# A change to a kernel

A Trainium2 kernel in raw Bass. Each change is traced through the code before it is run; then its result is given, and at the end why.

## The inputs

From the reference program:

~~~python
D_MODEL = 1024
BATCH = 1
SEQ = 256
DEPTH = 1
D_MIX = D_MODEL
D_POOL = D_MIX // 2
POOL_WINDOWS = (2, 4, 8, 16)
N_POOL_GROUPS = len(POOL_WINDOWS)
POOL_GROUP = D_POOL // N_POOL_GROUPS
D_ATTN = D_MIX - D_POOL
HEAD_DIM = 64
N_HEADS = D_ATTN // HEAD_DIM
DILATED_PATTERNS = ((128, 1), (512, 4), (2048, 16))
Q_BLOCK = 128
N_EXPERTS = 32
TOP_K = 4
D_EXPERT = D_MODEL
SWIGLU_LIMIT = 7.0
SWIGLU_ALPHA = 1.702
EPS = 1e-5
NEG_INF = -1e30
kernel_name = 'hybrid_pool_dilated_attn_moe'
_drawn_inputs = setup_inputs
def setup_inputs(seed: int = 0) -> dict:
    key = jax.random.key(seed)
    ks = jax.random.split(key, 14)
    f32 = jnp.float32
    d_in = D_POOL + 3 * D_ATTN
    nrm = lambda k, shape, scale: jax.random.normal(k, shape, f32) * scale
    return {
        'x': nrm(ks[0], (BATCH, SEQ, D_MODEL), 1.0),
        'g_mix': 1.0 + nrm(ks[1], (DEPTH, D_MODEL), 0.02),
        'w_in': nrm(ks[2], (DEPTH, D_MODEL, d_in), D_MODEL ** -0.5),
        'w_pool': nrm(ks[3], (DEPTH, N_POOL_GROUPS, POOL_GROUP, POOL_GROUP), POOL_GROUP ** -0.5),
        'pool_scale': 1.0 + nrm(ks[4], (DEPTH, D_POOL), 0.02),
        'w_out': nrm(ks[5], (DEPTH, D_MIX, D_MODEL), D_MIX ** -0.5),
        'g_ffn': 1.0 + nrm(ks[6], (DEPTH, D_MODEL), 0.02),
        'w_router': nrm(ks[7], (DEPTH, D_MODEL, N_EXPERTS), D_MODEL ** -0.5),
        'b_router': nrm(ks[8], (DEPTH, N_EXPERTS), 0.01),
        'w_gu': nrm(ks[9], (DEPTH, N_EXPERTS, D_MODEL, 2 * D_EXPERT), D_MODEL ** -0.5),
        'b_gu': nrm(ks[10], (DEPTH, N_EXPERTS, 2 * D_EXPERT), 0.01),
        'w_down': nrm(ks[11], (DEPTH, N_EXPERTS, D_EXPERT, D_MODEL), D_EXPERT ** -0.5),
        'b_down': nrm(ks[12], (DEPTH, N_EXPERTS, D_MODEL), 0.01),
        'g_final': 1.0 + nrm(ks[13], (D_MODEL,), 0.02),
    }
def setup_inputs(seed=0):
    import zlib
    import numpy as np
    out = dict(_drawn_inputs(seed))
    spreads = {}
    factors = {'b_gu': 8.0, 'b_down': 8.0, 'g_final': 2.745}
    for name, (base, spread) in spreads.items():
        noise = np.random.default_rng([zlib.crc32(name.encode()), seed]).standard_normal(out[name].shape)
        drawn = base * np.exp(spread * noise) if base else spread * noise
        out[name] = __import__('jax').numpy.asarray(drawn.astype(out[name].dtype))
    for name, factor in factors.items():
        out[name] = (out[name] * factor).astype(out[name].dtype)
    return out
~~~

## The kernel

This version passes the check below. Parts that the changes do not touch are left out, as marked.

~~~python
from contextlib import ExitStack
import concourse.bass as bass
import numpy as np
from concourse import mybir
F32 = mybir.dt.float32
F32R = mybir.dt.float32r
I32 = mybir.dt.int32
U32 = mybir.dt.uint32
ALU = mybir.AluOpType
ACT = mybir.ActivationFunctionType
AX = mybir.AxisListType
P = 128
T, D = 256, 1024
TT = T // P
DC = D // P
DP = 512
DA = 512
H, HD = 8, 64
WINDOWS = (2, 4, 8, 16)
PATTERNS = ((128, 1), (512, 4), (2048, 16))
E, K, FE = 32, 4, 1024
LIMIT, ALPHA, EPS = 7.0, 1.702, 1e-5
NEG = -1e30
SLOTS = 64
PAD = 16
N_IN = DP + 3 * DA
UW = 2048
RAW = 8
PLACE = (2, 3, 6, 7, 0, 1, 4, 5)
HALF = N_IN // 2
GU_U, DN_U = 4, 2
EARLY = RAW - GU_U
ITER_U = 2 * (GU_U + DN_U)
PRE_U = GU_U
PAIRS = E // 2
_AT, _n = {}, 0
for _name, _w in (("ident", P), ("earlier", P), ("ones", P), ("slots", SLOTS), ("experts", E),
                  ("limits", 4), ("lncount0", P), ("lncount1", 2 * P), ("invcount", 4 * PAD)):
    _AT[_name] = (_n, _n + _w)
    _n += _w
N_CONST = _n
def constants():
    c = np.zeros((P, N_CONST), np.float32)
    def put(name, a):
        lo, hi = _AT[name]
        c[:a.shape[0], lo:hi] = a
    r = np.arange(P)
    put("ident", np.eye(P))
    put("earlier", r[:, None] < r[None, :])
    put("ones", np.ones((P, P)))
    put("slots", np.tile(np.arange(SLOTS) + 1, (P, 1)))
    put("experts", np.tile(np.arange(E), (P, 1)))
    put("limits", np.tile([SLOTS, 2 * SLOTS, 3 * SLOTS, T], (P, 1)))
    diff = np.arange(T)[:, None] - np.arange(T)[None, :]
    seen = sum(((diff >= 0) & (diff % d == 0) & (diff // d <= w // d)).astype(np.float32) for w, d in PATTERNS)
    lncount = np.where(seen > 0, np.log(np.maximum(seen, 1)), NEG)
    put("lncount0", lncount[:P, :P])
    put("lncount1", lncount[P:])
    put("invcount", np.tile(np.concatenate([1.0 / np.minimum(np.arange(PAD) + 1.0, w) for w in WINDOWS]), (P, 1)))
    return c
def hybrid_layer(nc, x, g_mix, w_in, w_pool, pool_scale, w_out, g_ffn, w_router, b_router,
                 w_gu, b_gu, w_down, b_down, g_final, consts, out):
    KB = 1024
    with ExitStack() as ctx:
        def sem(name):
            return ctx.enter_context(nc.semaphore(name))
        base = (nc.sbuf_base + 31) // 32 * 32
        arena_bytes = 207 * KB + 768
        ctx.enter_context(nc.sbuf_tensor("arena", [P, arena_bytes // 4], F32))
        def at(name, shape, dt, off):
            size = 4
            for s in shape[1:]:
                size *= s
            assert off + size <= arena_bytes, (name, off, size)
            return nc.alloc_sbuf_tensor_at(name, shape, dt, offset=base + off)
        W = PAD + T
        raw = at("raw", [P, RAW, 2, UW], F32, 0)
        acc = at("acc", [P, TT, D], F32, 160 * KB)
        xT = at("xT", [P, DC, 2, SLOTS], F32, 136 * KB)
        gu = at("gu", [P, FE], F32, 140 * KB)
        gate = at("gate", [P, DC, SLOTS], F32, 144 * KB)
        lin = at("lin", [P, DC, SLOTS], F32, 146 * KB)
        sig = at("sig", [P, DC, SLOTS], F32, 148 * KB)
        actT = at("actT", [P, 2, DC, SLOTS], F32, 150 * KB)
        biased = at("biased", [P, DC, 2, SLOTS], F32, 154 * KB)
        dispT = at("dispT", [P, 2, TT, P], F32, 158 * KB)
        bdown = at("bdown", [P, 512], F32, 182 * KB)
        combT = at("combT", [P, TT, P], F32, 195 * KB + 256)
        ysc = at("ysc", [P, 2, 512], F32, 176 * KB)
        biasT = at("biasT", [P, 2 * DC, E], F32, 180 * KB)
        comb2 = at("comb2", [P, TT, P], F32, 182 * KB)
        h2 = at("h2", [P, TT, D], F32, 184 * KB)
        disp = at("disp", [P, TT, 2, SLOTS], F32, 192 * KB + 256)
        gated = at("gated", [P, TT, 2, 2, SLOTS], F32, 193 * KB + 256)
        gfin = at("gfin", [P, D], F32, 128 * KB)
        outs = at("outs", [P, TT, D], F32, 168 * KB)
        junk3 = [at(f"junk3{t}", [P, D], F32, (184 + 4 * t) * KB) for t in range(TT)]
        win = at("win", [P, 2, DC, HALF], F32, 0)
        winl = at("winl", [P, 2, DC, HALF], F32R, 0)
        winh = at("winh", [P, 2, DC, HALF], F32R, 64 * KB)
        wout = at("wout", [P, DC, D], F32, 128 * KB)
        woutl = at("woutl", [P, DC, D], F32R, 128 * KB)
        wouth = at("wouth", [P, DC, D], F32R, 64 * KB)
        hTh = at("hTh", [P, DC, T], F32R, 168 * KB)
        hTl = at("hTl", [P, DC, T], F32R, 176 * KB)
# ... lines 106 to 128 left out
        def small(name, shape, dt=F32):
            size = 4
            for s in shape[1:]:
                size *= s
            top[0] += (size + 31) // 32 * 32
            return at(name, shape, dt, top[0] - (size + 31) // 32 * 32)
# ... lines 135 to 162 left out
        most = small("most", [P, 1])
        over = small("over", [P, 4])
        nover = small("nover", [P, 1])
        further = small("further", [P, 1], I32)
# ... lines 167 to 169 left out
        ps = ctx.enter_context(nc.psum_tensor("ps", [P, 8, 512], F32))
        GU = (0, 2)
        Y = (4, 5)
        M = (6, 7)
        def c_(name, rows=P):
            lo, hi = _AT[name]
            return cst[0:rows, lo:hi]
        def bc(ap, *dims):
            return ap.broadcast_to(list(dims))
# ... lines 179 to 187 left out
        gT_loaded, gfin_loaded = sem("gT_loaded"), sem("gfin_loaded")
# ... lines 189 to 214 left out
        bgu_zeroed, bdown_zeroed = sem("bgu_zeroed"), sem("bdown_zeroed")
        unit_used = sem("unit_used")
        bias_turned, biasT_ready, bias_added = sem("bias_turned"), sem("biasT_ready"), sem("bias_added")
        gu_copied, outputs_ready = sem("gu_copied"), sem("outputs_ready")
        gu_turned, gate_clipped, up_clipped = sem("gu_turned"), sem("gate_clipped"), sem("up_clipped")
        sig_done, gsig_done, act_ready = sem("sig_done"), sem("gsig_done"), sem("act_ready")
        first_disp, disp_ready, gated_ready, gathered, xT_ready = (
            sem("first_disp"), sem("disp_ready"), sem("gated_ready"), sem("gathered"), sem("xT_ready"))
        pair_copied, disp_turned, dispT_ready = sem("pair_copied"), sem("disp_turned"), sem("dispT_ready")
        scattered, added, pair_taken = sem("scattered"), sem("added"), sem("pair_taken")
        def pair_of(i):
            return i % PAIRS
        def unit(j, half, k):
            n = half * ITER_U + PRE_U + k
            return n % RAW, (j * (2 * ITER_U // RAW) + (n // RAW + 1)) * 16
        def buffer(half, k):
            return (half * ITER_U + PRE_U + k) % RAW
        block = ctx.enter_context(nc.Block())
        @block.sync
        def _(sp):
            sp.dma_start(cst[:, 0:P], consts[:, 0:P]).then_inc(ident_loaded, 16)
            for t in range(TT):
                sp.dma_start(acc[:, t, :], x[0, t * P:(t + 1) * P, :]).then_inc(x_loaded[t], 16)
            for h in range(2):
                for c in range(DC):
                    sp.dma_start(win[:, h, c, :], w_in[0, c * P:(c + 1) * P, h * HALF:(h + 1) * HALF]).then_inc(
                        win_loaded[h][c], 16)
                    if h == 0 and c == 1:
                        sp.dma_start(cst[:, P:N_CONST], consts[:, P:N_CONST]).then_inc(const_loaded, 16)
            sp.dma_start(wrt[:], w_router[0].rearrange("(c p) e -> p c e", p=P)).then_inc(router_loaded, 16)
            sp.dma_start(brt[:], b_router.broadcast_to([P, E])).then_inc(router_loaded, 16)
            sp.dma_start(gT[:].rearrange("p (k r) -> p k r", r=2),
                         g_ffn.rearrange("a (k p r) -> p (a k) r", p=P, r=2)).then_inc(gT_loaded, 16)
            for b in range(DC // 2):
                sp.dma_start(wout[:, 2 * b:2 * b + 2, :], w_out[0, 2 * b * P:2 * (b + 1) * P, :].rearrange(
                    "(c p) n -> p c n", p=P)).then_inc(wout_loaded[b], 16)
            def load(e, first, s):
                dst = raw[:, PLACE[s]].rearrange("p r n -> p (r n)")
                if first < GU_U:
                    src = w_gu[0, bass.ds(e, 1), 2 * first * P:2 * (first + 1) * P, :].rearrange(
                        "a (p r) n -> p (a r n)", r=2)
                else:
                    u = first - GU_U
                    src = w_down[0, bass.ds(e, 1), 4 * u * P:4 * (u + 1) * P, :].rearrange(
                        "a (p r) n -> p (a r n)", r=4)
                sp.dma_start(dst, src).then_inc(raw_loaded[s], 16)
            sp.wait_ge(u_summed, 1)
            sp.dma_start(wpool[:], w_pool[0].rearrange("g c d -> c g d")).then_inc(wpool_loaded, 16)
            sp.wait_ge(win_used, 1)
            for c in range(GU_U):
                load(0, c, c)
            sp.wait_ge(ypool_done, 1)
            load(1, 0, 4)
            sp.wait_ge(probs_turned, 6)
            load(1, 1, 5)
            sp.wait_ge(half_projected, 1)
            load(1, 2, 6)
            sp.wait_ge(projected, 3)
            load(1, 3, 7)
            sp.dma_start(bgu[0:E, :], b_gu[0]).then_inc(bgu_loaded, 16)
            sp.wait_ge(logits, 2)
            sp.dma_start(gfin[:], g_final.rearrange("(a n) -> a n", a=1).broadcast_to([P, D])).then_inc(gfin_loaded, 16)
            sp.wait_ge(rounds_ready, 1)
            last_two = sp.snap(sp.value_load(further[0:1, 0:1], min_val=0, max_val=T // SLOTS - 1) * (PAIRS // 2) + (PAIRS // 2 - 1))
            def iteration(j, half, last):
                i = j * 2 + half
                a = pair_of(i) * 2
                nxt = pair_of(i + 1) * 2
                for k in range(EARLY, ITER_U + (0 if last else EARLY)):
                    if last and k in range(GU_U + DN_U, 2 * GU_U + DN_U):
                        continue
                    at_ = k - (GU_U if last and k >= 2 * GU_U + DN_U else 0)
                    sp.wait_ge(unit_used, i * ITER_U + PRE_U + at_ - RAW + 1)
                    s = buffer(half, at_)
                    if k < GU_U + DN_U:
                        load(a, k, s)
                    elif k < 2 * GU_U + DN_U:
                        load(nxt, k - GU_U - DN_U, s)
                    elif k < ITER_U:
                        load(a + 1, k - GU_U - DN_U, s)
                    else:
                        load(nxt + 1, k - ITER_U, s)
            sp.wait_ge(bdown_zeroed, 1)
            for h in range(2):
                sp.dma_start(bdown[h * SLOTS:h * SLOTS + E, :], b_down[0, :, h * 512:(h + 1) * 512]).then_inc(bdown_loaded, 16)
            with sp.Fori(0, last_two) as j:
                iteration(j, 0, False)
                iteration(j, 1, False)
            iteration(last_two, 0, False)
            iteration(last_two, 1, True)
            for t in (1, 0):
                sp.wait_ge(out_ready[t], 1)
                sp.dma_start(out[0, t * P:(t + 1) * P, :], outs[:, t, :]).then_inc(stored, 16)
            sp.wait_ge(stored, 16 * TT)
        @block.gpsimd
        def _(pool):
            steps = [0]
            def link(ins):
                steps[0] += 1
                ins.then_inc(pool_step, 1)
                pool.wait_ge(pool_step, steps[0])
            pool.memset(vau[:, :, :, HD:HD + 1], 1.0).then_inc(pads_ready, 1)
            pool.wait_ge(rsb_turned, 1)
            pool.memset(uT[:, :, 0:PAD], 0.0).then_inc(pads_ready, 1)
            pool.wait_ge(const_loaded, 16)
            pool.wait_ge(u_ready, 1)
            pool.wait_ge(pads_ready, 2)
            link(pool.tensor_tensor(wsA[:, :, 1:W], uT[:, :, 1:W], uT[:, :, 0:W - 1], ALU.add))
            link(pool.tensor_tensor(wsB[:, 1:4, 3:W], wsA[:, 1:4, 3:W], wsA[:, 1:4, 1:W - 2], ALU.add))
            link(pool.tensor_tensor(wsA[:, 2:4, 7:W], wsB[:, 2:4, 7:W], wsB[:, 2:4, 3:W - 4], ALU.add))
            pool.tensor_tensor(wsB[:, 3:4, 15:W], wsA[:, 3:4, 15:W], wsA[:, 3:4, 7:W - 8], ALU.add).then_inc(windows_summed, 1)
            pool.wait_ge(windows_summed, 1)
            for g, w in enumerate(WINDOWS):
                ins = pool.tensor_tensor(pooled[:, g, 0:PAD], (wsA, wsB)[g % 2][:, g, PAD:2 * PAD],
                                         c_("invcount")[:, g * PAD:(g + 1) * PAD], ALU.mult)
            link(ins)
            pool.wait_ge(means_ready, 1)
            pool.tensor_tensor(pooled[:], pooled[:], uT[:, :, PAD:W], ALU.subtract).then_inc(pooled_ready, 1)
            pool.wait_ge(projected, 3)
            pool.memset(comb2[:], 0.0).then_inc(comb2_zeroed, 1)
            pool.wait_ge(comb2_zeroed, 1)
            pool.memset(bgu[E:2 * E, :], 0.0).then_inc(bgu_zeroed, 1)
            pool.wait_ge(bgu_zeroed, 1)
            pool.memset(bgu[2 * E:P, :], 0.0).then_inc(bgu_zeroed, 1)
            pool.wait_ge(bgu_zeroed, 2)
            pool.wait_ge(comb_turned, 1)
            pool.memset(bdown[:], 0.0).then_inc(bdown_zeroed, 1)
            pool.wait_ge(rounds_ready, 1)
            last_pair = pool.snap(pool.value_load(further[0:1, 0:1], min_val=0, max_val=T // SLOTS - 1) * PAIRS + (PAIRS - 1))
            pool.wait_ge(gfin_loaded, 16)
            pool.wait_ge(added, last_pair * 4 + 2 + TT)
            pool.tensor_tensor(outs[:, 0, :], acc[:, 0, :], gfin[:], ALU.mult).then_inc(out_weighted, 1)
        @block.scalar
        def _(act):
            act.dma_start(vecs[0:DC, :], g_mix.rearrange("a (c p) -> (a c) p", p=P)).then_inc(vec_loaded, 16)
            act.dma_start(vecs[DC:DC + 4, :], pool_scale.rearrange("a (c p) -> (a c) p", p=P)).then_inc(vec_loaded, 16)
            act.dma_start(vecs[DC + 4:2 * DC + 4, :], g_ffn.rearrange("a (c p) -> (a c) p", p=P)).then_inc(vec_loaded, 16)
            act.wait_ge(ident_loaded, 16)
            act.activation(scrap[:, 0:1], c_("ident")[:, 0:1], ACT.Sqrt)
            def win_part(h, c):
                act.wait_ge(win_loaded[h][c], 16)
                act.activation(winh[:, h, c, :], win[:, h, c, :], ACT.Copy).then_inc(win_high[h], 1)
            def turned_high(b):
                act.wait_ge(x_turned, b + 1)
                for c in (2 * b, 2 * b + 1):
                    ins = act.activation(hTh[:, c, :], ps[:, b, (c % 2) * T:(c % 2 + 1) * T], ACT.Copy,
                                         scale=vecT[:, c:c + 1])
                ins.then_inc(hTh_ready, 1)
# ... lines 363 to 385 left out
            def wout_part(c):
                if c % 2 == 0:
                    act.wait_ge(wout_loaded[c // 2], 16)
                act.activation(wouth[:, c, :], wout[:, c, :], ACT.Copy).then_inc(wout_high, 1)
            act.wait_ge(u_summed, 1)
            for c in range(DC):
                wout_part(c)
            def exps(tile, sm):
                act.wait_ge(max_ready, tile + 1)
                for s in range(H):
                    ins = act.activation(sm[:, s, :], sm[:, s, :], ACT.Exp, bias=nmx[:, tile, s:s + 1])
                ins.then_inc(exp_done, 1)
# ... lines 398 to 422 left out
            def root(t):
                act.wait_ge(inv_ready, t + 2)
                act.activation(rs[:, t:t + 1], inv[:, t:t + 1], ACT.Sqrt).then_inc(rstd_ready, 1)
                act.wait_ge(rstd_ready, t + 2)
                act.activation(h2[:, t, :], acc[:, t, :], ACT.Copy, scale=rs[:, t:t + 1]).then_inc(scaled, 1)
            def copy_turned(count, t, c, n, bank):
                act.wait_ge(h2_turned, count)
                act.activation(h2T[:, c:c + n, t * P:(t + 1) * P], ps[:, bank, 0:n * P].rearrange("p (c t) -> p c t", c=n),
                               ACT.Copy).then_inc(h2T_act, 1)
# ... lines 432 to 448 left out
            act.activation(scrap[:, 4:5], c_("ident")[:, 0:1], ACT.Sigmoid)
            def gu_copy(e, half, used):
                act.wait_ge(unit_used, used)
                if not (isinstance(e, int) and e == 0):
                    act.wait_ge(gu_turned, e)
                act.activation(gu[:], ps[:, GU[half]:GU[half] + 2, :].rearrange("p a b -> p (a b)"),
                               ACT.Copy).then_inc(gu_copied, 1)
            def sigmoid(e):
                act.wait_ge(gate_clipped, e + 1)
                act.activation(sig[:], gate[:], ACT.Sigmoid, scale=ALPHA).then_inc(sig_done, 1)
            def y_copy(i, half, used):
                act.wait_ge(unit_used, used)
                if not isinstance(i, int):
                    act.wait_ge(scattered, i * 4)
                act.activation(ysc[:, half, :], ps[:, Y[half], :], ACT.Copy).then_inc(outputs_ready, 1)
            gu_copy(0, 0, PRE_U)
            act.wait_ge(rounds_ready, 1)
            last_pair = act.snap(act.value_load(further[0:1, 0:1], min_val=0, max_val=T // SLOTS - 1) * PAIRS + (PAIRS - 1))
            sigmoid(0)
            def used(i, k):
                return i * ITER_U + (PRE_U + k)
            def iteration(i, last):
                gu_copy(i * 2 + 1, 1, used(i, GU_U))
                sigmoid(i * 2 + 1)
                y_copy(i, 0, used(i, 6))
                if not last:
                    gu_copy(i * 2 + 2, 0, used(i, 10))
                    sigmoid(i * 2 + 2)
                    y_copy(i, 1, used(i, 12))
                else:
                    act.activation(scrap[:, 5:6], c_("ones")[:, 0:1], ACT.Sqrt)
                    act.wait_ge(unit_used, used(i, ITER_U - GU_U))
                    act.activation(ysc[0:SLOTS, 1, :], ps[0:SLOTS, Y[1], :], ACT.Copy).then_inc(outputs_ready, 1)
            iteration(0, False)
            with act.Fori(1, last_pair) as i:
                iteration(i, False)
            iteration(last_pair, True)
            for t in range(TT):
                act.wait_ge(added, last_pair * 4 + 2 + TT + 2 * t)
                act.activation(junk3[t][:], acc[:, t, :], ACT.Square, accum_out=ssq[:, t:t + 1]).then_inc(squares, 1)
            for t in range(TT):
# ... lines 490 to 492 left out
            act.wait_ge(out_weighted, 1)
            act.activation(outs[:, 0, :], outs[:, 0, :], ACT.Copy, scale=rs[:, 0:1]).then_inc(out_ready[0], 1)
        @block.vector
        def _(dve):
            steps = [0]
            def link(ins):
                steps[0] += 1
                ins.then_inc(dve_step, 1)
                dve.wait_ge(dve_step, steps[0])
# ... lines 502 to 504 left out
            def win_rest(h, c):
                dve.wait_ge(win_high[h], c + 1)
                dve.tensor_tensor(winl[:, h, c, :], win[:, h, c, :], winh[:, h, c, :].bitcast(F32),
                                  ALU.subtract).then_inc(win_low[h], 1)
            def turned_low(b):
                dve.wait_ge(hTh_ready, b + 1)
                for c in (2 * b, 2 * b + 1):
                    ins = dve.scalar_tensor_tensor(
                        out=hTl[:, c, :], in0=ps[:, b, (c % 2) * T:(c % 2 + 1) * T], scalar=vecT[:, c:c + 1],
                        in1=hTh[:, c, :].bitcast(F32), op0=ALU.mult, op1=ALU.subtract)
                ins.then_inc(hTl_ready, 1)
# ... lines 516 to 538 left out
            def by_rstd(out_, bank):
                return dve.tensor_tensor(out_, ps[:, bank:bank + 2, :].rearrange("p a (b t) -> p (a b) t", b=2),
                                         bc(rsb[:].rearrange("p (a t) -> p a t", a=1), P, 4, T), ALU.mult)
            dve.wait_ge(rsb_ready, 1)
            dve.wait_ge(u_summed, 1)
            by_rstd(uT[:, :, PAD:W], 4).then_inc(u_ready, 1)
            def wout_rest(c):
                dve.wait_ge(wout_high, c + 1)
                dve.tensor_tensor(woutl[:, c, :], wout[:, c, :], wouth[:, c, :].bitcast(F32),
                                  ALU.subtract).then_inc(wout_low, 1)
# ... lines 549 to 554 left out
            def mask_and_max(n, sm, bank, lncount, keys):
                dve.wait_ge(scores, n + 1)
                dve.scalar_tensor_tensor(
                    out=sm[:], in0=ps[:, bank:bank + H * keys // 512, :].rearrange("p a (b k) -> p (a b) k", k=keys),
                    scalar=rsq[:, 1 - n:2 - n], in1=bc(c_(lncount).rearrange("p (a k) -> p a k", a=1), P, H, keys),
                    op0=ALU.mult, op1=ALU.add).then_inc(masked, 1)
                dve.wait_ge(masked, n + 1)
                link(dve.tensor_reduce(mxs[:, n, :], sm[:], AX.X, ALU.max))
                dve.tensor_scalar(nmx[:, n, :], mxs[:, n, :], -1.0, None, ALU.mult).then_inc(max_ready, 1)
            dve.wait_ge(const_loaded, 16)
            mask_and_max(0, sm1, 4, "lncount1", 2 * P)
            mask_and_max(1, sm0, 0, "lncount0", P)
            dve.wait_ge(win_used, 1)
            dve.tensor_scalar(vau[:, 0, :, 0:HD], ps[:, 2, :].rearrange("p (h d) -> p h d", h=H), rs[:, 0:1], None,
                              ALU.mult).then_inc(v_ready, 1)
            for n in (1, 3, 5):
                dve.wait_ge(probs_turned, n + 1)
# ... lines 572 to 595 left out
            def add_mixer(t, lo, hi, count):
                dve.wait_ge(projected, count)
                return dve.tensor_tensor(acc[:, t, lo * 512:hi * 512],
                                         ps[:, 2 * t + lo:2 * t + hi, :].rearrange("p a b -> p (a b)"),
                                         acc[:, t, lo * 512:hi * 512], ALU.add)
            def copy_turned(count, t, c, n, bank):
                dve.wait_ge(h2_turned, count)
                dve.tensor_copy(h2T[:, c:c + n, t * P:(t + 1) * P],
                                ps[:, bank, 0:n * P].rearrange("p (c t) -> p c t", c=n)).then_inc(h2T_dve, 1)
            def inverse_tile(t, count):
                dve.wait_ge(squares, count + 1)
                link(dve.tensor_scalar(inv[:, t:t + 1], ssq[:, t:t + 1], 1.0 / D, EPS, ALU.mult, ALU.add))
                dve.reciprocal(inv[:, t:t + 1], inv[:, t:t + 1]).then_inc(inv_ready, 1)
# ... lines 609 to 627 left out
            def gather_copy(job, count):
                dve.wait_ge(gathered, count)
                dve.tensor_tensor(xT[:, 4 * job:4 * job + 4].rearrange("p c e s -> p c (e s)"),
                                  ps[:, M[job], :].rearrange("p (c s) -> p c s", c=4),
                                  bc(gT[:, 4 * job:4 * job + 4].rearrange("p (c a) -> p c a", a=1), P, 4, P),
                                  ALU.mult).then_inc(xT_ready, 1)
            dve.wait_ge(router_loaded, 32)
            dve.wait_ge(gT_loaded, 16)
# ... lines 636 to 649 left out
            top(1)
            dve.tensor_scalar(nv1[:], v8[:, :, 0], -1.0, None, ALU.mult).then_inc(top_ready, 1)
            first_slots(1, ps[:, 3, 0:E]).then_inc(disp_ready, 1)
            dve.wait_ge(exp4_done, 2)
            link(dve.reciprocal(r4[:], s4[:]))
            link(dve.tensor_tensor(g4[:], e4[:], bc(r4[:].rearrange("p (t a) -> p t a", a=1), P, TT, K), ALU.mult))
            gather_copy(0, 1)
            gather_copy(1, 2)
            dve.wait_ge(ranked, 3)
            link(dve.tensor_reduce(most[:], ps[:, 5, 0:E], AX.X, ALU.max))
            link(dve.tensor_scalar(over[:], c_("limits"), most[:, 0:1], None, ALU.is_lt))
            link(dve.tensor_reduce(nover[:], over[:], AX.X, ALU.add))
            dve.tensor_copy(further[:], nover[:]).then_inc(rounds_ready, 1)
            link(dve.tensor_tensor(weighted[:].rearrange("p t k e -> p (t k) e"),
                                   onehot[:].rearrange("p t k e -> p (t k) e"),
                                   bc(g4[:].rearrange("p t (k a) -> p (t k) a", a=1), P, TT * K, E), ALU.mult))
            link(dve.tensor_reduce(comb[:], weighted[:].rearrange("p t k e -> p t e k"), AX.X, ALU.add))
            dve.wait_ge(comb2_zeroed, 1)
            for h in range(2):
                ins = dve.tensor_copy(comb2[:, :, h * SLOTS:h * SLOTS + E], comb[:])
            ins.then_inc(comb_ready, 1)
            def pair_ranks(e):
                dve.tensor_copy(cpair[:], comb[:, :, bass.ds(e, 2)])
                dve.tensor_copy(rpair[:], rank[:, :, bass.ds(e, 2)]).then_inc(pair_copied, 1)
            def build_gated(count):
                dve.wait_ge(pair_copied, count)
                for t in range(TT):
                    for a in range(2):
                        ins = dve.tensor_scalar(gated[:, t, a, :, :],
                                                bc(c_("slots").rearrange("p (a s) -> p a s", a=1), P, 2, SLOTS),
                                                rpair[:, t, a:a + 1], cpair[:, t, a:a + 1], ALU.is_equal, ALU.mult)
                ins.then_inc(gated_ready, 1)
            def build_disp(e):
                for t in range(TT):
                    mine = rank[:, t, bass.ds(e, 2)].rearrange("p (a b) -> p a b", b=1)
                    ins = dve.tensor_tensor(disp[:, t, :, :],
                                            bc(c_("slots").rearrange("p (a s) -> p a s", a=1), P, 2, SLOTS),
                                            bc(mine, P, 2, SLOTS), ALU.is_equal)
                ins.then_inc(disp_ready, 1)
            def next_round(e, count):
                dve.wait_ge(disp_ready, count)
                dve.wait_ge(pair_copied, count)
                dve.tensor_scalar(rank[:, :, bass.ds(e, 2)], rank[:, :, bass.ds(e, 2)], -float(SLOTS), None,
                                  ALU.add).then_inc(pair_taken, 1)
            dve.wait_ge(comb_ready, 1)
            pair_ranks(0)
            build_gated(1)
            next_round(0, 1)
            dve.wait_ge(rounds_ready, 1)
            last_pair = dve.snap(dve.value_load(further[0:1, 0:1], min_val=0, max_val=T // SLOTS - 1) * PAIRS + (PAIRS - 1))
            dve.wait_ge(comb_turned, 1)
            dve.tensor_copy(combT[:], ps[:, 4, 0:T].rearrange("p (t q) -> p t q", t=TT)).then_inc(combT_ready, 1)
            turned = ps[:, M[0]:M[0] + 2, :].rearrange("p a (m s) -> p (a m) s", s=SLOTS)
            def clip(n, e):
                dve.wait_ge(gu_turned, n + 1)
                dve.tensor_tensor(biased[:].rearrange("p m x s -> p (m x) s"), turned,
                                  bc(biasT[:, :, bass.ds(e, 1)], P, 2 * DC, SLOTS), ALU.add).then_inc(bias_added, 1)
                dve.wait_ge(bias_added, n + 1)
                dve.tensor_scalar(gate[:], biased[:, :, 0, :], LIMIT, None, ALU.min).then_inc(gate_clipped, 1)
                dve.tensor_scalar(lin[:], biased[:, :, 1, :], -LIMIT, LIMIT, ALU.max, ALU.min).then_inc(up_clipped, 1)
            def swiglu(e, half):
                dve.wait_ge(sig_done, e + 1)
                dve.tensor_tensor(sig[:], gate[:], sig[:], ALU.mult).then_inc(gsig_done, 1)
                dve.wait_ge(gsig_done, e + 1)
                dve.scalar_tensor_tensor(out=actT[:, half], in0=lin[:], scalar=1.0, in1=sig[:], op0=ALU.add,
                                         op1=ALU.mult).then_inc(act_ready, 1)
            def add_scattered(i, job):
                dve.wait_ge(scattered, i * 4 - 4 + (job + 1))
                part = acc[:, job // 2, (job % 2) * 512:(job % 2 + 1) * 512]
                dve.tensor_tensor(part, ps[:, M[job % 2], :], part, ALU.add).then_inc(added, 1)
# ... lines 720 to 722 left out
            clip(0, 0)
            def iteration(i, last):
                swiglu(i * 2, 0)
                if not isinstance(i, int):
                    for job in range(4):
                        add_scattered(i, job)
                dve.wait_ge(disp_turned, i + 1)
                dve.tensor_copy(dispT[:].rearrange("p a t q -> p (a t q)"), ps[:, M[0], :]).then_inc(dispT_ready, 1)
                mine = 0 if isinstance(i, int) else dve.snap(pair_of(i) * 2)
                if not last:
                    dve.wait_ge(pair_taken, i + 1)
                    e = 2 if isinstance(i, int) else dve.snap(pair_of(i + 1) * 2)
                    build_disp(e)
                    pair_ranks(e)
                    build_gated(i + 2)
                    next_round(e, i + 2)
                    gather_copy(0, i * 2 + 3)
                    gather_copy(1, i * 2 + 4)
                clip(i * 2 + 1, mine + 1)
                swiglu(i * 2 + 1, 1)
                if not last:
                    clip(i * 2 + 2, e)
# ... lines 745 to 747 left out
            iteration(last_pair, True)
            dve.wait_ge(unit_used, (last_pair + 1) * ITER_U)
            dve.wait_ge(scattered, last_pair * 4)
            dve.tensor_copy(ysc[SLOTS:P, 1, :], ps[SLOTS:P, Y[1], :]).then_inc(outputs_ready, 1)
            for job in range(4):
                dve.wait_ge(scattered, last_pair * 4 + (job + 1))
                part = acc[:, job // 2, (job % 2) * 512:(job % 2 + 1) * 512]
                dve.tensor_tensor(part, ps[:, job, :], part, ALU.add).then_inc(added, 1)
            dve.wait_ge(gfin_loaded, 16)
            inverse_tile(0, 2 * TT + 1)
            dve.wait_ge(added, last_pair * 4 + 4 + TT)
            link(dve.tensor_tensor(outs[:, 1, :], acc[:, 1, :], gfin[:], ALU.mult))
            inverse_tile(1, 2 * TT + 2)
            dve.wait_ge(rstd_ready, 5)
            dve.tensor_scalar(outs[:, 1, :], outs[:, 1, :], rs[:, 1:2], None, ALU.mult).then_inc(out_ready[1], 1)
        @block.tensor
        def _(pe):
            def mm(out_, lhsT, rhs, start=True, stop=True, shared=False):
                return pe.matmul(out_, lhsT, rhs, start=start, stop=stop, skip_group_check=shared)
            pe.wait_ge(ident_loaded, 16)
# ... lines 768 to 841 left out
            def turn_probs(n):
                for j in range(4):
                    src = sm0[:, 4 * (n - 4) + j, :] if n >= 4 else sm1[:, 2 * n + j // 2, (j % 2) * P:(j % 2 + 1) * P]
                    ins = pe.transpose(ps[:, 4 + n % 4, j * P:(j + 1) * P], src, c_("ident"))
                ins.then_inc(probs_turned, 1)
# ... lines 847 to 859 left out
            turn_probs(5)
            def attend(tile, bank):
                for h in range(H):
                    s = (h % 2) * 4 + h // 2
# ... lines 864 to 891 left out
            def turn_chunks(t, chunks, bank):
                for n, c in enumerate(chunks):
                    ins = pe.transpose(ps[:, bank, n * P:(n + 1) * P], acc[:, t, c * P:(c + 1) * P], c_("ident"))
                return ins
            def route(t, chunks):
                for c in chunks:
                    ins = mm(ps[:, t, 0:E], h2T[:, c, t * P:(t + 1) * P], wrt[:, c, :], start=c == 0, stop=c == DC - 1)
                return ins
            def first_gather(t, job):
                for c in range(4 * job, 4 * job + 4):
                    ins = mm(ps[:, M[job], (c % 4) * P:(c % 4 + 1) * P],
                             h2[:, t, :].rearrange("p (k q r) -> p k r q", q=P, r=2)[:, c // 2, c % 2, :],
                             disp[:, t, :, :], start=t == 0 and c % 4 == 0, stop=t == TT - 1, shared=True)
                return ins
# ... lines 906 to 933 left out
            pe.wait_ge(mask_ready, 2)
            mm(ps[:, 3, 0:E], c_("earlier"), mask[:, 1, :], start=False, shared=True).then_inc(ranked, 1)
            mm(ps[:, 5, 0:E], c_("ones"), mask[:, 0, :], stop=False)
            mm(ps[:, 5, 0:E], c_("ones"), mask[:, 1, :], start=False).then_inc(ranked, 1)
            pe.wait_ge(disp_ready, 1)
            pe.wait_ge(scaled, 2)
            first_gather(1, 0).then_inc(gathered, 1)
            first_gather(1, 1).then_inc(gathered, 1)
            def gather(job):
# ... lines 943 to 947 left out
                ins.then_inc(gathered, 1)
            def gu_unit(half, c, s, value):
                r = c % 2
                if r == 0:
                    pe.wait_ge(raw_loaded[s], value)
                for b in range(2):
                    for h in range(2):
                        col = h * FE + b * 512
                        ins = mm(ps[h * SLOTS:(h + 1) * SLOTS, GU[half] + b, :], xT[:, c, half, :],
                                 raw[:, PLACE[s], r, col:col + 512], start=c == 0, stop=c == DC - 1)
                if r == 1:
                    ins.then_inc(unit_used, 1)
            def down_unit(half, u, s, value):
                pe.wait_ge(raw_loaded[s], value)
                for r in range(4):
                    m = 4 * u + r
                    for h in range(2):
                        col = r % 2 * D + h * 512
                        ins = mm(ps[h * SLOTS:(h + 1) * SLOTS, Y[half], :], actT[:, half, m, :],
                                 raw[:, PLACE[s], r // 2, col:col + 512], start=m == 0, stop=m == DC - 1)
                ins.then_inc(unit_used, 1)
            def turn_gu(e):
                pe.wait_ge(gu_copied, e + 1)
                for m in range(DC):
                    ins = pe.transpose(ps[:, M[m // 4], (m % 4) * P:(m % 4 + 1) * P],
                                       gu[:].rearrange("p (u q r) -> p u r q", q=P, r=4)[:, m // 4, m % 4, :], c_("ident"))
                ins.then_inc(gu_turned, 1)
            def scatter(t, biases):
                for h in range(2):
                    rows = slice(h * SLOTS, (h + 1) * SLOTS)
# ... lines 978 to 993 left out
            for m in range(DC):
                for h in range(2):
                    col = 2 * m + h
                    src = bgu[:, h * FE:(h + 1) * FE].rearrange("e (u q r) -> e u r q", q=P, r=4)[:, m // 4, m % 4, :]
                    ins = mm(ps[:, 2, col * E:(col + 1) * E], src, c_("ident")[:, 0:E], start=col == 0,
                             stop=col == 2 * DC - 1, shared=True)
            ins.then_inc(bias_turned, 1)
            turn_gu(0)
            pe.wait_ge(biasT_ready, 1)
            last_two = pe.snap(pe.value_load(further[0:1, 0:1], min_val=0, max_val=T // SLOTS - 1) * (PAIRS // 2) + (PAIRS // 2 - 1))
            def iteration(j, half, last, first=False, biases=False):
                i = j * 2 + half
                for k in range(DC):
                    gu_unit(1, k, *unit(j, half, k // 2))
                    if k == 1:
                        pe.wait_ge(gate_clipped, i * 2 + 1)
                        pe.wait_ge(up_clipped, i * 2 + 1)
                    if k == 1 and not first:
                        pe.wait_ge(outputs_ready, i * 2)
                        if biases:
                            pe.wait_ge(bdown_loaded, 32)
                            pe.wait_ge(combT_ready, 1)
                        scatter(0, biases)
                    if k == 2 and not first:
                        pe.wait_ge(added, i * 4 - 4 + (TT + 2))
                        scatter(1, biases)
                    if k == 3:
                        if not first:
                            pe.wait_ge(added, i * 4 - 4 + (TT + 3))
                        pe.wait_ge(gated_ready, i + 1)
                        for a in range(2):
                            for t in range(TT):
                                ins = pe.transpose(ps[:, M[0], (2 * a + t) * P:(2 * a + t + 1) * P],
                                                   gated[:, t, a, :, :].rearrange("p c s -> p (c s)"), c_("ident"))
                        ins.then_inc(disp_turned, 1)
                pe.wait_ge(act_ready, i * 2 + 1)
                down_unit(0, 0, *unit(j, half, 4))
                if not last:
                    pe.wait_ge(disp_ready, i + 2)
                    pe.wait_ge(dispT_ready, i + 1)
                    gather(0)
                    if not first:
                        pe.wait_ge(added, i * 4 - 4 + (TT + 4))
                    gather(1)
                    pe.wait_ge(xT_ready, i * 2 + 4)
                else:
                    pe.wait_ge(dispT_ready, i + 1)
                    pe.wait_ge(added, i * 4 - 4 + (TT + 4))
                turn_gu(i * 2 + 1)
                down_unit(0, 1, *unit(j, half, 5))
                gap = GU_U if last else 0
                if not last:
                    for k in range(DC):
                        gu_unit(0, k, *unit(j, half, 6 + k // 2))
                pe.wait_ge(act_ready, i * 2 + 2)
                for u in range(DN_U):
                    down_unit(1, u, *unit(j, half, 10 + u - gap))
                    if u == 0 and not last:
                        pe.wait_ge(gate_clipped, i * 2 + 2)
                        pe.wait_ge(up_clipped, i * 2 + 2)
                        turn_gu(i * 2 + 2)
                    if u == 0 and last:
                        pe.wait_ge(outputs_ready, i * 2 + 1)
                        last_scatter(0)
            def last_scatter(a):
                for t in range(TT):
                    for h in range(2):
                        rows = slice(h * SLOTS, (h + 1) * SLOTS)
                        ins = mm(ps[:, 2 * t + h, :], dispT[rows, a, t, :], ysc[rows, a, :], start=a == 0, stop=a == 1)
                        if a == 1:
                            ins.then_inc(scattered, 1)
            iteration(0, 0, False, first=True)
            iteration(0, 1, False)
            with pe.Fori(1, last_two) as j:
                iteration(j, 0, False)
                iteration(j, 1, False)
            iteration(last_two, 0, False, biases=True)
            iteration(last_two, 1, True)
            pe.wait_ge(outputs_ready, last_two * 4 + 5)
            last_scatter(1)
_INS = ["x", "g_mix", "w_in", "w_pool", "pool_scale", "w_out", "g_ffn", "w_router", "b_router",
        "w_gu", "b_gu", "w_down", "b_down", "g_final"]
def kernel(**inputs):
    import concourse.bacc as bacc
    from concourse.bass_utils import run_bass_kernel_spmd
    nc = bacc.Bacc("TRN2", target_bir_lowering=False, num_devices=1)
    arrays, args = {}, []
    for name in _INS + ["consts"]:
        a = np.ascontiguousarray(constants() if name == "consts" else inputs[name])
        arrays[f"in_{name}"] = a
        args.append(nc.dram_tensor(f"in_{name}", a.shape, mybir.dt.from_np(a.dtype), kind="ExternalInput").ap())
    args.append(nc.dram_tensor("out", (1, T, D), F32, kind="ExternalOutput").ap())
# ... lines 1086 to 1089 left out
~~~

## The check

Each version is built for the chip and then run in the instruction-level simulator with its race detector on. The run must end, and the outputs must be finite and agree with the reference within bounds. A version can fail by a data race, a semaphore race, a deadlock, NaN or inf, wrong values, a read of memory that it has not written, or a refusal by the build. The simulator fills memory that was never written with NaN and refuses most reads of bytes that still belong to an earlier tile.

## Change 1, to the kernel above

~~~diff
--- before.py
+++ after.py
@@ -25,17 +25,19 @@
 PAD = 16
 N_IN = DP + 3 * DA
 UW = 2048
-RAW = 8
-PLACE = (2, 3, 6, 7, 0, 1, 4, 5)
+RAW = 9
+PLACE = (2, 3, 6, 7, 0, 1, 4, 5, 8)
 HALF = N_IN // 2
 GU_U, DN_U = 4, 2
 EARLY = RAW - GU_U
 ITER_U = 2 * (GU_U + DN_U)
 PRE_U = GU_U
 PAIRS = E // 2
+ROUND_TRIPLES = (6, 5, 5, 0)
+MORE = sum(ROUND_TRIPLES)
 _AT, _n = {}, 0
 for _name, _w in (("ident", P), ("earlier", P), ("ones", P), ("slots", SLOTS), ("experts", E),
-                  ("limits", 4), ("lncount0", P), ("lncount1", 2 * P), ("invcount", 4 * PAD)):
+                  ("limits", 4), ("triples", 4), ("lncount0", P), ("lncount1", 2 * P), ("invcount", 4 * PAD)):
     _AT[_name] = (_n, _n + _w)
     _n += _w
 N_CONST = _n
@@ -50,6 +52,7 @@
     put("ones", np.ones((P, P)))
     put("slots", np.tile(np.arange(SLOTS) + 1, (P, 1)))
     put("experts", np.tile(np.arange(E), (P, 1)))
+    put("triples", np.tile(ROUND_TRIPLES, (P, 1)))
     put("limits", np.tile([SLOTS, 2 * SLOTS, 3 * SLOTS, T], (P, 1)))
     diff = np.arange(T)[:, None] - np.arange(T)[None, :]
     seen = sum(((diff >= 0) & (diff % d == 0) & (diff // d <= w // d)).astype(np.float32) for w, d in PATTERNS)
@@ -76,8 +79,8 @@
         W = PAD + T
         raw = at("raw", [P, RAW, 2, UW], F32, 0)
         acc = at("acc", [P, TT, D], F32, 160 * KB)
-        xT = at("xT", [P, DC, 2, SLOTS], F32, 136 * KB)
-        gu = at("gu", [P, FE], F32, 140 * KB)
+        xT = at("xT", [P, DC, 2, SLOTS], F32, 168 * KB)
+        gu = at("gu", [P, FE], F32, 172 * KB)
         gate = at("gate", [P, DC, SLOTS], F32, 144 * KB)
         lin = at("lin", [P, DC, SLOTS], F32, 146 * KB)
         sig = at("sig", [P, DC, SLOTS], F32, 148 * KB)
@@ -92,8 +95,8 @@
         h2 = at("h2", [P, TT, D], F32, 184 * KB)
         disp = at("disp", [P, TT, 2, SLOTS], F32, 192 * KB + 256)
         gated = at("gated", [P, TT, 2, 2, SLOTS], F32, 193 * KB + 256)
-        gfin = at("gfin", [P, D], F32, 128 * KB)
-        outs = at("outs", [P, TT, D], F32, 168 * KB)
+        gfin = at("gfin", [P, D], F32, 112 * KB)
+        outs = at("outs", [P, TT, D], F32, 116 * KB)
         junk3 = [at(f"junk3{t}", [P, D], F32, (184 + 4 * t) * KB) for t in range(TT)]
         win = at("win", [P, 2, DC, HALF], F32, 0)
         winl = at("winl", [P, 2, DC, HALF], F32R, 0)
@@ -224,11 +227,14 @@
         scattered, added, pair_taken = sem("scattered"), sem("added"), sem("pair_taken")
         def pair_of(i):
             return i % PAIRS
-        def unit(j, half, k):
-            n = half * ITER_U + PRE_U + k
-            return n % RAW, (j * (2 * ITER_U // RAW) + (n // RAW + 1)) * 16
-        def buffer(half, k):
-            return (half * ITER_U + PRE_U + k) % RAW
+        def unit(j, third, k):
+            if j is None:
+                n = PRE_U + k
+                return n % RAW, (n // RAW + 1) * 16
+            n = ITER_U + PRE_U + third * ITER_U + k
+            return n % RAW, j * (3 * ITER_U // RAW * 16) + (n // RAW + 1) * 16
+        def number(j, third):
+            return 0 if j is None else j * 3 + (third + 1)
         block = ctx.enter_context(nc.Block())
         @block.sync
         def _(sp):
@@ -273,35 +279,40 @@
             load(1, 3, 7)
             sp.dma_start(bgu[0:E, :], b_gu[0]).then_inc(bgu_loaded, 16)
             sp.wait_ge(logits, 2)
-            sp.dma_start(gfin[:], g_final.rearrange("(a n) -> a n", a=1).broadcast_to([P, D])).then_inc(gfin_loaded, 16)
+            load(0, GU_U, RAW - 1)
             sp.wait_ge(rounds_ready, 1)
-            last_two = sp.snap(sp.value_load(further[0:1, 0:1], min_val=0, max_val=T // SLOTS - 1) * (PAIRS // 2) + (PAIRS // 2 - 1))
-            def iteration(j, half, last):
-                i = j * 2 + half
+            triples = sp.snap(sp.value_load(further[0:1, 0:1], min_val=0, max_val=MORE) + 4)
+            def iteration(j, third, last):
+                i = number(j, third)
                 a = pair_of(i) * 2
                 nxt = pair_of(i + 1) * 2
                 for k in range(EARLY, ITER_U + (0 if last else EARLY)):
                     if last and k in range(GU_U + DN_U, 2 * GU_U + DN_U):
                         continue
                     at_ = k - (GU_U if last and k >= 2 * GU_U + DN_U else 0)
-                    sp.wait_ge(unit_used, i * ITER_U + PRE_U + at_ - RAW + 1)
-                    s = buffer(half, at_)
+                    sp.wait_ge(unit_used, i * ITER_U + (PRE_U + at_ - RAW + 1))
+                    s = unit(j, third, at_)[0]
                     if k < GU_U + DN_U:
                         load(a, k, s)
                     elif k < 2 * GU_U + DN_U:
                         load(nxt, k - GU_U - DN_U, s)
                     elif k < ITER_U:
                         load(a + 1, k - GU_U - DN_U, s)
+                    elif k < ITER_U + GU_U:
+                        load(nxt + 1, k - ITER_U, s)
                     else:
-                        load(nxt + 1, k - ITER_U, s)
+                        load(nxt, k - ITER_U, s)
             sp.wait_ge(bdown_zeroed, 1)
             for h in range(2):
                 sp.dma_start(bdown[h * SLOTS:h * SLOTS + E, :], b_down[0, :, h * 512:(h + 1) * 512]).then_inc(bdown_loaded, 16)
-            with sp.Fori(0, last_two) as j:
-                iteration(j, 0, False)
-                iteration(j, 1, False)
-            iteration(last_two, 0, False)
-            iteration(last_two, 1, True)
+            iteration(None, 0, False)
+            with sp.Fori(0, triples) as j:
+                for third in range(3):
+                    iteration(j, third, False)
+            iteration(triples, 0, False)
+            iteration(triples, 1, False)
+            iteration(triples, 2, True)
+            sp.dma_start(gfin[:], g_final.rearrange("(a n) -> a n", a=1).broadcast_to([P, D])).then_inc(gfin_loaded, 16)
             for t in (1, 0):
                 sp.wait_ge(out_ready[t], 1)
                 sp.dma_start(out[0, t * P:(t + 1) * P, :], outs[:, t, :]).then_inc(stored, 16)
@@ -340,7 +351,7 @@
             pool.wait_ge(comb_turned, 1)
             pool.memset(bdown[:], 0.0).then_inc(bdown_zeroed, 1)
             pool.wait_ge(rounds_ready, 1)
-            last_pair = pool.snap(pool.value_load(further[0:1, 0:1], min_val=0, max_val=T // SLOTS - 1) * PAIRS + (PAIRS - 1))
+            last_pair = pool.snap(pool.value_load(further[0:1, 0:1], min_val=0, max_val=MORE) * 3 + (PAIRS - 1))
             pool.wait_ge(gfin_loaded, 16)
             pool.wait_ge(added, last_pair * 4 + 2 + TT)
             pool.tensor_tensor(outs[:, 0, :], acc[:, 0, :], gfin[:], ALU.mult).then_inc(out_weighted, 1)
@@ -463,7 +474,7 @@
                 act.activation(ysc[:, half, :], ps[:, Y[half], :], ACT.Copy).then_inc(outputs_ready, 1)
             gu_copy(0, 0, PRE_U)
             act.wait_ge(rounds_ready, 1)
-            last_pair = act.snap(act.value_load(further[0:1, 0:1], min_val=0, max_val=T // SLOTS - 1) * PAIRS + (PAIRS - 1))
+            last_pair = act.snap(act.value_load(further[0:1, 0:1], min_val=0, max_val=MORE) * 3 + (PAIRS - 1))
             sigmoid(0)
             def used(i, k):
                 return i * ITER_U + (PRE_U + k)
@@ -657,7 +668,8 @@
             gather_copy(1, 2)
             dve.wait_ge(ranked, 3)
             link(dve.tensor_reduce(most[:], ps[:, 5, 0:E], AX.X, ALU.max))
-            link(dve.tensor_scalar(over[:], c_("limits"), most[:, 0:1], None, ALU.is_lt))
+            link(dve.scalar_tensor_tensor(out=over[:], in0=c_("limits"), scalar=most[:, 0:1], in1=c_("triples"),
+                                          op0=ALU.is_lt, op1=ALU.mult))
             link(dve.tensor_reduce(nover[:], over[:], AX.X, ALU.add))
             dve.tensor_copy(further[:], nover[:]).then_inc(rounds_ready, 1)
             link(dve.tensor_tensor(weighted[:].rearrange("p t k e -> p (t k) e"),
@@ -696,7 +708,7 @@
             build_gated(1)
             next_round(0, 1)
             dve.wait_ge(rounds_ready, 1)
-            last_pair = dve.snap(dve.value_load(further[0:1, 0:1], min_val=0, max_val=T // SLOTS - 1) * PAIRS + (PAIRS - 1))
+            last_pair = dve.snap(dve.value_load(further[0:1, 0:1], min_val=0, max_val=MORE) * 3 + (PAIRS - 1))
             dve.wait_ge(comb_turned, 1)
             dve.tensor_copy(combT[:], ps[:, 4, 0:T].rearrange("p (t q) -> p t q", t=TT)).then_inc(combT_ready, 1)
             turned = ps[:, M[0]:M[0] + 2, :].rearrange("p a (m s) -> p (a m) s", s=SLOTS)
@@ -1000,11 +1012,11 @@
             ins.then_inc(bias_turned, 1)
             turn_gu(0)
             pe.wait_ge(biasT_ready, 1)
-            last_two = pe.snap(pe.value_load(further[0:1, 0:1], min_val=0, max_val=T // SLOTS - 1) * (PAIRS // 2) + (PAIRS // 2 - 1))
-            def iteration(j, half, last, first=False, biases=False):
-                i = j * 2 + half
+            triples = pe.snap(pe.value_load(further[0:1, 0:1], min_val=0, max_val=MORE) + 4)
+            def iteration(j, third, last, first=False, biases=False):
+                i = number(j, third)
                 for k in range(DC):
-                    gu_unit(1, k, *unit(j, half, k // 2))
+                    gu_unit(1, k, *unit(j, third, k // 2))
                     if k == 1:
                         pe.wait_ge(gate_clipped, i * 2 + 1)
                         pe.wait_ge(up_clipped, i * 2 + 1)
@@ -1027,7 +1039,7 @@
                                                    gated[:, t, a, :, :].rearrange("p c s -> p (c s)"), c_("ident"))
                         ins.then_inc(disp_turned, 1)
                 pe.wait_ge(act_ready, i * 2 + 1)
-                down_unit(0, 0, *unit(j, half, 4))
+                down_unit(0, 0, *unit(j, third, 4))
                 if not last:
                     pe.wait_ge(disp_ready, i + 2)
                     pe.wait_ge(dispT_ready, i + 1)
@@ -1040,14 +1052,14 @@
                     pe.wait_ge(dispT_ready, i + 1)
                     pe.wait_ge(added, i * 4 - 4 + (TT + 4))
                 turn_gu(i * 2 + 1)
-                down_unit(0, 1, *unit(j, half, 5))
+                down_unit(0, 1, *unit(j, third, 5))
                 gap = GU_U if last else 0
                 if not last:
                     for k in range(DC):
-                        gu_unit(0, k, *unit(j, half, 6 + k // 2))
+                        gu_unit(0, k, *unit(j, third, 6 + k // 2))
                 pe.wait_ge(act_ready, i * 2 + 2)
                 for u in range(DN_U):
-                    down_unit(1, u, *unit(j, half, 10 + u - gap))
+                    down_unit(1, u, *unit(j, third, 10 + u - gap))
                     if u == 0 and not last:
                         pe.wait_ge(gate_clipped, i * 2 + 2)
                         pe.wait_ge(up_clipped, i * 2 + 2)
@@ -1062,14 +1074,14 @@
                         ins = mm(ps[:, 2 * t + h, :], dispT[rows, a, t, :], ysc[rows, a, :], start=a == 0, stop=a == 1)
                         if a == 1:
                             ins.then_inc(scattered, 1)
-            iteration(0, 0, False, first=True)
-            iteration(0, 1, False)
-            with pe.Fori(1, last_two) as j:
-                iteration(j, 0, False)
-                iteration(j, 1, False)
-            iteration(last_two, 0, False, biases=True)
-            iteration(last_two, 1, True)
-            pe.wait_ge(outputs_ready, last_two * 4 + 5)
+            iteration(None, 0, False, first=True)
+            with pe.Fori(0, triples) as j:
+                for third in range(3):
+                    iteration(j, third, False)
+            iteration(triples, 0, False)
+            iteration(triples, 1, False, biases=True)
+            iteration(triples, 2, True)
+            pe.wait_ge(outputs_ready, triples * 6 + 9)
             last_scatter(1)
 _INS = ["x", "g_mix", "w_in", "w_pool", "pool_scale", "w_out", "g_ffn", "w_router", "b_router",
         "w_gu", "b_gu", "w_down", "b_down", "g_final"]
~~~

### Trace

**1. The hunks.**
- `RAW` 8→9, `PLACE` gains 8: `raw` spans 0–144 KB, `EARLY` = 5, one more `raw_loaded` index.
- `ROUND_TRIPLES`, `MORE` = 16, a 4-column constant "triples": `cst` grows by 16 bytes.
- `xT` to 168 KB, `gu` to 172 KB, `gfin` to 112 KB, `outs` to 116 KB.
- `unit` and `number` count in triples; `buffer` is removed.
- SP: the early `gfin` DMA becomes `load(0, GU_U, RAW - 1)`; new loop; `gfin` DMA moved behind the loop.
- Pool, ACT, DVE: `last_pair` = `further`·3 + 15.
- DVE: `over` comes from a `scalar_tensor_tensor`.
- PE: loop in triples, `biases=True` on `(triples, 1)`, last wait `triples * 6 + 9`.

**2. Trip counts.** With f = `further`, `triples` = f+4, and the last iteration is `number(triples, 2)` = 3f+15, equal to `last_pair`. Values of f are 0, 6, 11, 16, giving 16, 34, 49, 64 iterations for 16, 32, 48, 64 needed. Do surplus iterations add wrong output? `next_round` lowers `rank` by 64 each visit, so the surplus pair matches no slot. The mean load is 256·4/32 = 32 tokens per expert, so f = 0 is likely. The old final wait was `last_two * 4 + 5` with i = 2·last_two+1, that is 2i+3. The new one is 6·triples+9 = 2(3·triples+3)+3. They agree.

**3. Slots and `raw_loaded` values.** The global unit number is n = 12i+4+k, the slot n % 9, the value (n//9+1)·16. For `j` given, n = 36j+16+12·third+k, and 36/9 = 4 gives `j * 64`, matching `3 * ITER_U // RAW * 16`.
- Units 0–3: expert 0 gu, slots 0–3. Units 4–7: expert 1 gu, slots 4–7. Unit 8: `load(0, 4, 8)`, down part 0 of expert 0, read by `down_unit(0, 0, *unit(None, 0, 4))` at slot 8, value 16.
- i = 0, SP k = 5: n = 9, slot 0, wait `unit_used` ≥ 1; unit 0 was the last user.
- k = 16 takes the new `else`: `load(nxt, 4, s)`, n = 20, which iteration 1 reads as its k = 4.
- i = 7 (j = 2, third 0), k = 5: n = 93, slot 3, value 128 + (21//9+1)·16 = 176 = (93//9+1)·16.
- i = 15, last: k = 5 gives n = 189 (slot 0); k = 10, 11 give `at_` 6, 7, so n = 190, 191 (slots 1, 2). PE reads `10 + u - gap` = 6, 7.

Each load waits for `unit_used` ≥ n−8, the completion of unit n−9, so each slot semaphore has one DMA in flight. The creation of `raw_loaded` and PE's units 0–3 are in lines left out.

**4. Place 8 against `wout`.** Place 8 is 128–144 KB; `wout`/`woutl` is 128–160 KB. Is `woutl` dead when the load is issued? The load follows `sp.wait_ge(projected, 3)` and `sp.wait_ge(logits, 2)`. `route` reads `h2T`, copied from transposes of `acc` after `add_mixer`, which waits on `projected`. The projection matmuls come earlier on PE, and the Trainium skill, "TensorE: Matmul & The Clock Gate", states that matmuls end in program order. So `logits` ≥ 2 closes this.

**5. `xT` and `gu`.** `xT` is 8·2·64·4 = 4096 bytes at 168–172 KB; `gu` is 4096 bytes at 172–176 KB, ending where `ysc` starts. Both lie on `hTh`, dead after the input projection. The addresses of `h2T`, `bgu`, `onehot` and others are in lines 106–128, left out, so overlap with them cannot be tested.

**6. The new DVE instruction.** `in0`, `in1` and `most[:, 0:1]` all start at partition 0 in SBUF, `in0` and `in1` of shape [128, 4], `most[:, 0:1]` of shape [128, 1], fp32: legal. "triples" lies inside the `cst[:, P:N_CONST]` DMA, and DVE has passed `dve.wait_ge(const_loaded, 16)`. `link` stands before and after it.

**7. `bdown` with biases.** `biases=True` falls on i = 14, once, behind `pe.wait_ge(bdown_loaded, 32)` and `combT_ready`; it was also the second-last iteration before. The bias term enters once.

**8. The moved `gfin` DMA.** `gfin` is 112–116 KB. Place 7 is 112–128 KB, and `PLACE[3]` = 7, so `gfin` lies inside the buffer of slot 3. Has PE finished reading slot 3 when SP issues this DMA?
- No wait stands between `iteration(triples, 2, True)` and `sp.dma_start(gfin[:], ...)`.
- SP's last wait is for k = 11, `at_` = 7: `unit_used` ≥ 180 + (4+7−9+1) = 183.
- A count of 183 means units 0 to 182 have been consumed.
- Slot 3 is used by n ≡ 3 mod 9: 183 = 20·9+3. The next, 192, does not exist, since the last unit is 191.
- Unit 183 is i = 14, k = 11: `down_unit(1, 1, ...)`, whose `ins.then_inc(unit_used, 1)` raises the count to 184, not 183.
- Its first matmul (r = 0, h = 0) reads `raw[:, 7, 0, 0:512]`, bytes 112–114 KB; h = 1 reads 114–116 KB. These are exactly the bytes of `gfin`.

The wait at 183 frees unit 182 (slot 2, place 6), which is what load 191 needs. For other f, the last i = 3f+15 gives n = 36f+183, again slot 3. No earlier SP wait is larger, so nothing orders the DMA write after PE's reads of unit 183. A second pair exists: the load of unit 183 into place 7 signals `raw_loaded[3]`, on which SP never waits, and count 183 does not imply it. The Trainium skill, "DMA: Bandwidth & Descriptors", states that two DMAs issued from one queue are not ordered in their writes without a wait on the first one's semaphore. In time, PE runs `turn_gu` between units 182 and 183, behind `gate_clipped`, `up_clipped` and `gu_copied`, while SP issues the `gfin` DMA right after load 191; the overwrite can really land first. The removed early DMA stood directly behind `sp.wait_ge(logits, 2)`, which stays.

**9. `outs` at 116–124 KB.** It is also in place 7. Pool writes after `added` ≥ 15·4+2+TT, and DVE after `unit_used` ≥ 192 and later `added` waits. The `added` counts come from the last scatters, which follow unit 183 on PE. These writes are ordered. Pool and DVE both wait on `gfin_loaded` ≥ 16 before reading `gfin`, and SP issues that DMA before waiting on `out_ready`, so no cycle forms.

**10. Last-iteration count.** DVE waits for `unit_used` ≥ 16·12 = 192; PE makes 4 + 15·12 + 8 = 192 increments. It is reached.

**11. Weighing.** The slot ring, trip counts and final waits are consistent. The one fault in the printed lines is step 8: the `gfin` DMA writes 112–116 KB after `unit_used` ≥ 183, while unit 183 reads those bytes until the count reaches 184. The missing order holds on every schedule, so the race detector should report it before any wrong value is compared. Earlier faults from unseen lines (overlap at 168–176 KB, space for `cst`, the ninth semaphore) are possible but not shown. The forecast is a data race.

Verdict before the run: it fails with a data race (chance of passing: 6 in 100).

### Result

The version failed with a data race.

~~~text
RaceCondition: Single-core race (core 0)
WRITE(gfin_67) without proper synchronization with prior op WRITE(raw_49) that updates raw_loaded3 to 336, but this WRITE only waited on raw_loaded3 >= 320. Both are SDMA packets (numbered per (queue, engine) ring, over the whole run, in the order their producers registered them): prior is packets on HWDGE queue of SP (qSPDynamicHW) engines 0,1,2,3,4,5,6,7,8,9,10,11,12,13,14,15 (#214 on engine 0); current is packets on HWDGE queue of SP (qSPDynamicHW) engines 0,1,2,3,4,5,6,7,8,9,10,11,12,13,14,15 (#223 on engine 0): same ring (engine 0), but no packet from #214 up to (not including) #223 carri [cut]
Prior Instruction I-744 :  SP DMACopy out=[dt.float32@raw_49_set+28672:[[36864, 128], [1, 4096]], R64[SP_bcreg0_lo:SP_bcreg0_hi]] in=[dt.float32@in_w_down_set:R[SP_tmp_742][[4096, 128], [1, 4096]], R64[SP_bcreg0_lo:SP_bcreg0_hi]] queue=qSPDynamicHW mode=Copy oob_is_err=True cce_op=AluOpType.bypass single_packet=False ant_dge_precooked=True  update:S[raw_loaded3]+=16
Current Instruction I-813 :  SP DMACopy out=[dt.float32@gfin_67_set:[[1024, 128], [1, 1024]]] in=[dt.float32@in_g_final_set:[[0, 128], [1, 1024]]] queue=qSPDynamicHW mode=Copy oob_is_err=True cce_op=AluOpType.bypass single_packet=False ant_dge_precooked=True  update:S[gfin_loaded]+=16
~~~

## Trying a fix

Step 8 found this, its second pair included. I-744 loads unit 183 into place 7 and lifts `raw_loaded3` to 336; I-813 writes `gfin` there, knowing only 320. The message is cut after "carri". SP needs `unit_used` ≥ 184, which covers both the load and PE's reads.

~~~diff
--- before.py
+++ after.py
@@ -313,4 +313,5 @@
             iteration(triples, 1, False)
             iteration(triples, 2, True)
+            sp.wait_ge(unit_used, number(triples, 2) * ITER_U + PRE_U)
             sp.dma_start(gfin[:], g_final.rearrange("(a n) -> a n", a=1).broadcast_to([P, D])).then_inc(gfin_loaded, 16)
             for t in (1, 0):
~~~

With i = 3f+15, the wait is for 36f+184, or 184 at f = 0. PE reaches it after waiting for the load and reading unit 183, without needing `gfin`, so no cycle forms. Later increments follow the counted ones on PE. The `outs` writes are already ordered. The run got as far as this DMA, so an earlier hidden fault is less likely; the output tail and final values remain the risk. Chance of passing: 90 in 100.

The patched version passed the check.

The pass confirms that waiting for `unit_used` ≥ 184 removes the reported race; the patched version was not run on a chip. The patch cures the fault and keeps every part of the change. No other slot is free sooner: units 183 to 191 are the last users of the nine slots, and slot 3 has the first of them.

## Why change 1 failed

The rule that decides the case comes from the Trainium skill, "DMA: Bandwidth & Descriptors": one queue does not order the writes of two DMAs; a wait on the first one's completion semaphore, directly or through another engine, gives the order. In the patch it comes through PE, which waits on `raw_loaded[3]` before it reads unit 183 and raises `unit_used` to 184 afterwards. Before the change `gfin` lay at 128 KB, past the end of `raw`, so no unit's load or read touched its bytes.

A chip is exposed too (not run): nothing keeps `g_final` from replacing weights that `down_unit(1, 1, ...)` has yet to read.

The trace in hindsight. Step 8 decided it and holds. It led with PE's reads; the message reports what it called the second pair, the load against the `gfin` DMA. Both come from one missing wait, and the patched version has neither.

The value in the message confirms `further` = 0 for this input, which step 2 called likely; values 6, 11 and 16 were not run. Step 3 (ninth `raw_loaded`, units 0–3), step 4 (`logits`, `projected`) and step 5 (other tensors at 168–176 KB) rested on left-out lines. The pass with one added wait settles those doubts, and the space for `cst`, for the build and the simulator only.

To carry over. When a DMA's destination is moved into a slot of a buffer ring, compute the last unit that uses that slot and check that the new write is ordered after both that unit's load and its last read. A wait for that unit's consumption count gives both, where the consumer has waited for the load. The wait of the preceding load frees only that load's own slot, and sharing a queue does not order one DMA's write after another DMA's write.
